# Gated linear attention and short-convolution block with gated feed-forward, eight cores

A Trainium2 kernel in raw Bass for eight cores, and a series of changes to it. Each change is traced through the code, then its result is given.

Each of eight cores normalises a 1024-token prefix and its own 1168 tokens, builds the decayed prefix state `Mt`, then runs gated linear attention, a short convolution and a gated feed-forward layer. `P.op` and `P.dma` record every instruction with read and write keys, and the ordering between engines is derived from those keys. PE fills `ps` banks, handed out by `dbank()` for many groups; ACT and DVE empty them into SBUF tiles that share one byte arena. Weights are copied from `wflat` by DMAs on the pool queue into a four-slot `ring`, with `holder` and `released` guarding slot reuse. In the prefix phase 16 units use three `Apre`/`Bpre` slots, and a list `msteps` interleaves the own-token normalisation and gate work with the 32 `Mt` matmul groups.

## The inputs

The reference program's inputs, by name, type and shape, before any split over the cores:

~~~text
x_prompt: float32 [4, 2048, 2048]
x_sample: float32 [128, 8, 2048]
state_conv: float32 [1, 128, 2, 1024]
state_gla: float32 [1, 128, 4, 256, 512]
state_ffn_conv: float32 [1, 128, 2, 5632]
meta_tokens: float32 [16, 2048]
norm_mix_g: float32 [1, 2048]
w_in: float32 [1, 2048, 13328]
conv_mix_w: float32 [1, 3, 1024]
w_conv_out: float32 [1, 1024, 2048]
w_gate_up: float32 [1, 16, 1024]
b_gate: float32 [1, 1024]
gla_norm_g: float32 [1, 512]
w_gla_out: float32 [1, 2048, 2048]
w_o: float32 [1, 2048, 2048]
norm_ffn_g: float32 [1, 2048]
w_ffn_up: float32 [1, 2048, 11264]
ffn_conv_w: float32 [1, 3, 5632]
ffn_conv_b: float32 [1, 5632]
w_ffn_down: float32 [1, 5632, 2048]
final_norm_g: float32 [2048]
~~~

## The kernel

This version passes the check below. Parts that the changes do not touch are left out, as marked.

~~~python
import contextlib
import numpy as np
import concourse.bass as bass
import concourse.mybir as mybir
from concourse.bass_utils import run_bass_kernel_spmd
F32 = mybir.dt.float32
BF16 = mybir.dt.bfloat16
AF = mybir.ActivationFunctionType
ALU = mybir.AluOpType
AX = mybir.AxisListType
D = 2048
KC = 16
DFF = 5632
FC = 44
DCV = 1024
LEAD = 16
NPO = LEAD + 1024
NS = 128
T = NPO + NS
TP = 1024
EPS = 1e-6
H0 = 14
TH = T - H0
NT_ALL = [(0, 390), (390, 389), (779, 389)]
# ... lines 25 to 27 left out
NT_PRE = [(0, 512), (512, 512)]
CH_OWN = [(0, LEAD)] + [(LEAD + i * 128, 128) for i in range(8)]
CH_PRE = [(i * 128, 128) for i in range(8)]
SAMPLE = (NPO, NS)
TILES_OWN = CH_OWN + [SAMPLE]
OUT_TILES = [(LEAD + i * 128, 128) for i in range(9)]
NSLOT = 4
SLOT = 4096
NCOL = 34
FPARTS = [12, 12, 12, 8]
NAS = 14
SR_G, SR_V, SR_C, SR_A = 0.34, 0.34, 0.30, 0.30
O_CB, O_CC, O_CH, O_Q, O_K, O_V, O_G, O_ALR, O_GA, O_GB = 0, 1024, 2048, 3072, 4096, 5120, 7168, 9216, 9232, 11280
C_GMIX, C_GFFN, C_GGLA, C_CW, C_FW, C_FB = 0, 16, 32, 36, 60, 192
NCST = 236
NOSYNC_SAME = ("pe",)
class _Op:
    __slots__ = ("eng", "fn", "deps", "sig", "sigcnt", "lane", "lanecnt", "is_dma", "ph")
    def __init__(self, eng, fn, is_dma=False, lane=None):
        self.eng = eng
        self.fn = fn
        self.deps = []
        self.sig = False
        self.sigcnt = 0
        self.lane = lane
        self.lanecnt = 0
        self.is_dma = is_dma
class Prog:
    ENGS = ("pe", "act", "dve", "pool", "sp")
    COMPUTE = ("pe", "act", "dve", "pool")
# ... lines 58 to 80 left out
    def _track(self, o, reads, writes):
        o.ph = self.phase
        deps = {}
        def add(d):
            if d is not None and d is not o:
                deps[id(d)] = d
# ... lines 87 to 109 left out
    def op(self, eng, fn, reads=(), writes=()):
        o = _Op(eng, fn)
        self._track(o, reads, writes)
        self.ops[eng].append(o)
        return o
    def dma(self, eng, fn, lane, reads=(), writes=()):
        o = _Op(eng, fn, is_dma=True, lane=lane)
        self.lane_cnt[lane] = self.lane_cnt.get(lane, 0) + 1
        o.lanecnt = self.lane_cnt[lane]
        self.lane_last[lane] = o
        self._track(o, reads, writes)
        self.ops[eng].append(o)
        return o
# ... lines 123 to 137 left out
    def emit(self):
# ... lines 139 to 154 left out
        with contextlib.ExitStack() as st:
            sem_e = {e: st.enter_context(nc.semaphore("s_" + e)) for e in self.COMPUTE}
            sem_l = {l: st.enter_context(nc.semaphore("l%d" % i)) for i, l in enumerate(lanes)}
# ... lines 158 to 203 left out
def fparts():
    out, c = [], 0
    for n in FPARTS:
        out.append((c, n))
        c += n
    return out
def ffn_order():
    parts = fparts()
    seq = []
    for p, (c0, n) in enumerate(parts):
        for q in range(n // 2):
            if p and q == 1:
                seq.append(("down", p - 1))
            seq.append(("up", p, c0 // 2 + q))
    seq.append(("down", len(parts) - 1))
    return seq
# ... lines 220 to 252 left out
def ring_slots(pl):
    out, pos = [], 0
    for (_, _, kcn, _, ncol) in pl:
        need = -(-kcn * ncol // SLOT)
        if pos % NSLOT + need > NSLOT:
            pos += NSLOT - pos % NSLOT
        out.append([(pos + q) % NSLOT for q in range(need)])
        pos += need
    return out
def plan_offsets(pl):
    offs, o = [], 0
    for (_, _, kcn, _, ncol) in pl:
        offs.append(o)
        o += 128 * kcn * ncol
    return offs, o
def build_nc(scopes=False):
# ... lines 269 to 271 left out
    def din(name, shape):
        return nc.dram_tensor(name, shape, F32, kind="ExternalInput").ap()
    def dout(name, shape):
        return nc.dram_tensor(name, shape, F32, kind="ExternalOutput").ap()
# ... lines 276 to 297 left out
    P = Prog(nc)
    P.scopes = scopes
    es = contextlib.ExitStack()
    def sb(name, shape, dt=F32):
        return es.enter_context(nc.sbuf_tensor("sb_sb_" + name, shape, dt))
    def mm(out, lhsT, rhs, start, stop, r, w):
        P.op("pe", lambda e: e.matmul(out, lhsT=lhsT, rhs=rhs, start=start, stop=stop), reads=r, writes=w)
    def tr(out, in_, ident, r, w):
        P.op("pe", lambda e: e.transpose(out, in_, ident), reads=r, writes=w)
    def act(out, in_, func, r, w, bias=None, scale=None, accum=None):
        kw = {}
        if bias is not None:
            kw["bias"] = bias
        if scale is not None:
            kw["scale"] = scale
        if accum is not None:
            kw["accum_out"] = accum
        P.op("act", lambda e: e.activation(out=out, in_=in_, func=func, **kw), reads=r, writes=w)
    def tt(out, in0, in1, op, r, w, eng="dve"):
        P.op(eng, lambda e: e.tensor_tensor(out=out, in0=in0, in1=in1, op=op), reads=r, writes=w)
    def ts(out, in0, s1, op0, r, w, s2=None, op1=None, eng="dve"):
        if op1 is None:
            P.op(eng, lambda e: e.tensor_scalar(out=out, in0=in0, scalar1=s1, scalar2=None, op0=op0), reads=r, writes=w)
        else:
            P.op(eng, lambda e: e.tensor_scalar(out=out, in0=in0, scalar1=s1, scalar2=s2, op0=op0, op1=op1),
                 reads=r, writes=w)
    def stt(out, in0, scalar, in1, op0, op1, r, w):
        P.op("dve", lambda e: e.scalar_tensor_tensor(out=out, in0=in0, scalar=scalar, in1=in1, op0=op0, op1=op1),
             reads=r, writes=w)
    def cp(out, in_, r, w, eng="dve"):
        P.op(eng, lambda e: e.tensor_copy(out=out, in_=in_), reads=r, writes=w)
    def memset(ap, val, w, eng="pool"):
        P.op(eng, lambda e: e.memset(ap, val), writes=w)
    ulane = {"n": 0}
    def dma(out, in_, lane, r=(), w=(), eng="sp"):
        if lane is None:
            ulane["n"] += 1
            lane = ("u", ulane["n"])
        P.dma(eng, lambda e: e.dma_start(out=out, in_=in_), lane=lane, reads=r, writes=w)
    ps = es.enter_context(nc.psum_tensor("ps", [128, 8, 512], F32))
# ... lines 338 to 351 left out
    PSB = lambda b: ("ps", b)
    arena_start = (nc.sbuf_base + 63) // 64 * 64
    ARF = nc.sbuf_top - arena_start - 128
    es.enter_context(nc.sbuf_tensor("sb_fence", [128, ARF // 4], F32))
    AR = (ARF - NSLOT * SLOT * 2) // 64 * 64
# ... lines 357 to 372 left out
        def __init__(self, off, limit=None):
            self.off = off
            self.limit = limit
        def __call__(self, name, shape, dt=F32, key=None, keys=None):
            nbytes = int(np.prod(shape[1:])) * (4 if dt == F32 else 2)
            o = (self.off + 63) // 64 * 64
            self.off = o + nbytes
            if self.limit is not None:
                assert self.off <= self.limit, (name, self.off, self.limit)
            return AT(name, shape, dt, o, key, keys)
    BIGB = 16 * T * 2
    R0, R1, R2 = 0, BIGB, 2 * BIGB
    HB = 4 * TH * 2
    O_MT = [R1 + (HB * (h_ + 1) + 31) // 32 * 32 for h_ in range(4)]
    O_AB = (O_MT[3] + 8192 + 63) // 64 * 64
    SMPB = 31616
    O_SMP = (AR - SMPB) // 64 * 64
# ... lines 390 to 393 left out
    NTK = ["nT"] + [("nT", i_) for i_ in range(10)]
# ... lines 395 to 397 left out
    A = tA("Ao", [128, 2, T], F32, keys=[("A", 0), ("A", 1)])
    B = tA("Bo", [128, 2, T], F32, keys=[("B", 0), ("B", 1)])
# ... lines 400 to 403 left out
    O_VS = tA.off - 4096
    rm = tA("rmo", [128, T], BF16, key="rm")
    O_LATE = tA.off
    tL = Bump(O_LATE, O_SMP)
    KE = tL("KE", [128, 2, T], BF16, keys=[("KE", 0), ("KE", 1)])
    QE = tL("QE", [128, 2, T], BF16, key="QEall")
    U = tL("U", [128, 2, 512], F32, keys=[("U", 0), ("U", 1)])
# ... lines 411 to 417 left out
    QX = [tS("QX%d" % i, [128, 2, 248], BF16, key=("QX", i)) for i in range(2)]
    KX = [tS("KX%d" % i, [128, 128], BF16, key=("KX", i)) for i in range(2)]
# ... lines 420 to 431 left out
    O_KDT = O_LATE + 8 * D * 2
    KDt = AT("KDt", [128, 8, 1024], BF16, O_KDT, keys=[("KDt", 0), ("KDt", 1)])
    O_X0 = O_KDT + 16384
    O_PU = O_AB + D * 4
# ... lines 436 to 445 left out
    osp = [AT("osp%d" % i, [16, T], BF16, O_PU + 4 * T + 2 * T * i) for i in range(2)]
    for i_, (t0, tn) in enumerate(NT_ALL):
        P.reg(("A6", i_), O_A6 + 2 * t0, O_A6 + 2 * (t0 + tn))
        for q_ in range(2):
            P.reg(("osp", q_, i_), O_PU + 4 * T + 2 * T * q_ + 2 * t0, O_PU + 4 * T + 2 * T * q_ + 2 * (t0 + tn))
    assert 8 * T <= 4 * T * 4 - D * 4
    def split3(v, kv, hi, khi, lo, klo, c0, c1):
        act(hi[0:16, c0:c1], v[0:16, c0:c1], AF.Copy, [kv], [khi])
        tt(v[0:16, c0:c1], v[0:16, c0:c1], hi[0:16, c0:c1], ALU.subtract, [kv, khi], [kv])
        cp(lo[0][0:16, c0:c1], v[0:16, c0:c1], [kv], [klo[0]])
        tt(v[0:16, c0:c1], v[0:16, c0:c1], lo[0][0:16, c0:c1], ALU.subtract, [kv, klo[0]], [kv])
        cp(lo[1][0:16, c0:c1], v[0:16, c0:c1], [kv], [klo[1]])
    def spread(dst, kd, lo, klo, order, c0, c1):
        for i_, q_ in enumerate(order):
            s_, k_ = (dst, kd) if q_ == 0 else (lo[q_ - 1], klo[q_ - 1])
            dma(dst[16 * (i_ + 1):16 * (i_ + 2), c0:c1], s_[0:16, c0:c1], None, r=[k_], w=[(kd, i_)])
    W6K = ["W6"] + [("W6", i_) for i_ in range(5)]
    def A6K(i):
        return [("A6", i)] + [(("A6", i), i_) for i_ in range(5)]
    def nTk(i):
        t0, tn = NT_ALL[i]
        return ["nT"] + [("nT", k_) for k_, (a_, n_) in enumerate(TILES_OWN) if a_ < t0 + tn and t0 < a_ + n_]
    xbo = [O_X0, O_AB, O_KDT, O_KDT + 8192, R1]
    xb = [AT("xb%d" % i, [128, D], F32, o, key=("xb", i)) for i, o in enumerate(xbo)]
    xno = [AT("xno%d" % i, [128, D], BF16, R1 + i * D * 2, key=("xno", i)) for i in range(2)]
    P.phase = "P1"
    xsrc = [(xp, t0, n) for (t0, n) in CH_PRE] + [(xo, t0, n) for (t0, n) in TILES_OWN]
    xbuf = [0, 1, 2, 3, 4, 0, 1, 4] + [i % 2 for i in range(10)]
    def load_x(i):
        if i < len(xsrc):
            src, t0, n = xsrc[i]
            dma(xb[xbuf[i]][0:n, :], src[t0:t0 + n, :], ("x", i), w=[("xb", xbuf[i])])
    load_x(0)
    dma(identf[:], ident_d, None, w=["identf"])
    dma(cst[:], cst_d, None, w=["cst"])
    load_x(1)
    dma(wg[0:16, :], wg_d[0:16, :], None, w=["wg"])
    dma(bg[:], bg_d, None, w=["bg"])
    for i_ in range(2, 5):
        load_x(i_)
    dma(maskp[:], maskp_d, None, w=["maskp"])
    dma(masks[:], masks_d, None, w=["masks"])
    dma(seqmt[:], seqmt_d, None, w=["seqmt"])
    dma(alrw[:].rearrange("p k n -> p (k n)"), walr_d, None, w=["alrw"], eng="pool")
    cp(identb[:], identf[:], ["identf"], ["identb"])
    memset(ones[:], 1.0, ["ones"], eng="dve")
    rslots = ring_slots(pl)
    wstate = {"next_dma": 0, "next_use": 0, "released": 0}
    holder = {}
    def issue_block_dma():
        i = wstate["next_dma"]
        wstate["next_dma"] += 1
        (_, _, kcn, _, ncol) = pl[i]
        n = kcn * ncol
        s = rslots[i][0]
        for q in rslots[i]:
            holder[q] = i
        src = wflat[offs[i]:offs[i] + 128 * n].rearrange("(p n) -> p n", p=128)
        for c0 in range(0, n, 2048):
            c1 = min(n, c0 + 2048)
            dma(ring[:, s * SLOT + c0:s * SLOT + c1], src[:, c0:c1], ("w", s), r=[("xb", 2 + i)] if i < 2 else [],
                w=[("ring", s + c0 // SLOT)], eng="pool")
    def prefetch():
        wstate["released"] = wstate["next_use"]
        while wstate["next_dma"] < len(pl):
            if any(holder.get(q, -1) >= wstate["released"] for q in rslots[wstate["next_dma"]]):
                break
            issue_block_dma()
    def view_block(i):
        (_, _, kcn, _, ncol) = pl[i]
        s = rslots[i][0]
        v = ring[:, s * SLOT:s * SLOT + kcn * ncol].rearrange("p (k n) -> p k n", k=kcn)
        return v, [("ring", q) for q in rslots[i]]
    def next_block():
        i = wstate["next_use"]
        if wstate["next_dma"] <= i:
            prefetch()
        wstate["next_use"] += 1
        assert wstate["next_dma"] > i
        return view_block(i)
    prefetch()
    rot3 = {"b": 0}
    def dbank():
        rot3["b"] = (rot3["b"] + 1) % 3
        return rot3["b"]
    BP, BO, BT, BS = (3, 4), 5, 6, 7
    def grp(bank, M, N, lhs, rhs, kcn, reads):
        for kc in range(kcn):
            mm(ps[0:M, bank, 0:N], lhs(kc), rhs(kc), kc == 0, kc == kcn - 1, reads, [PSB(bank)])
    def grp4(bank, M, N, lhs, rhs, reads):
        for kc in range(KC):
            j = kc % 4
            mm(ps[32 * j:32 * j + M, bank, 0:N], lhs(kc), rhs(kc), kc < 4, kc >= KC - 4, reads, [PSB(bank)])
    def sum4(bank, M, N, tmp, ktmp, out, kout):
        cp(tmp, ps[0:M, bank, 0:N], [PSB(bank)], ktmp)
        for j in range(1, 4):
            o_, k_ = (out, kout) if j == 3 else (tmp, ktmp)
            tt(o_, tmp, ps[32 * j:32 * j + M, bank, 0:N], ALU.add, ktmp + [PSB(bank)], k_)
    def cgrp(blk, rk, j, src, skeys, t0, tn, kcn=16):
        bank = dbank()
        grp(bank, 128, tn, lambda kc: blk[:, kc, j * 128:(j + 1) * 128], lambda kc: src[:, kc, t0:t0 + tn],
            kcn, rk + skeys)
        return bank
    def norm1(i, xn, kn):
        src, t0, n = xsrc[i]
        kx, x = ("xb", xbuf[i]), xb[xbuf[i]]
        act(xn[0:n], x[0:n, :], AF.Square, [kx], [kn, ("st1", i)], accum=st1[0:n, i, 0:1])
        act(st1[0:n, i, 1:2], st1[0:n, i, 0:1], AF.Ln, [("st1", i)], [("st1a", i)], scale=1.0 / D, bias=EPS)
        act(st1[0:n, i, 2:3], st1[0:n, i, 1:2], AF.Exp, [("st1a", i)], [("st1b", i)], scale=-0.5)
        ts(xn[0:n], x[0:n, :], st1[0:n, i, 2:3], ALU.mult, [kx, ("st1b", i)], [kn])
    def norm2h(xn, kn, n, dst, dkeys, half):
        bank = 6 + half
        for k8 in range(8):
            kc = half * 8 + k8
            tr(psb[:, bank, k8 * 128:k8 * 128 + n], xn[0:n, kc * 128:(kc + 1) * 128],
               identb[0:n, 0:n], [kn, "identb"], [PSB(bank)])
        gview = cst[:, C_GMIX + half * 8:C_GMIX + half * 8 + 8].unsqueeze(2).to_broadcast([128, 8, n])
        pview = psb[:, bank, 0:1024].rearrange("p (k t) -> p k t", k=8)[:, :, 0:n]
        tt(dst(half), pview, gview, ALU.mult, [PSB(bank), "cst"], dkeys)
    def pre1(i):
        norm1(i, xnp[:, i, :], ("xnp", i))
        load_x({0: 5, 1: 6, 4: 7, 5: 8, 6: 9}.get(i, 99))
    def pre2(i, half):
        hf, q = i // 4, i % 4
        norm2h(xnp[:, i, :], ("xnp", i), 128,
               lambda half: npT[:, hf, half * 8:half * 8 + 8, q * 128:(q + 1) * 128], [("npT", hf)], half)
    def own1(i):
        norm1(8 + i, xno[i % 2][:, :], ("xno", i % 2))
        load_x(8 + i + 2)
    def own2(i, half):
        t0, n = TILES_OWN[i]
        norm2h(xno[i % 2][:, :], ("xno", i % 2), n,
               lambda half: nT[:, half * 8:half * 8 + 8, t0:t0 + n], [("nT", i)], half)
    def alr_pre(hf):
        bank = dbank()
        grp4(bank, 16, 512, lambda kc: alrw[:, kc, :], lambda kc: npT[:, hf, kc, :], ["alrw", ("npT", hf)])
        al_ = alrp[0:16, hf * 512:(hf + 1) * 512]
        sum4(bank, 16, 512, al_, [("alrp", hf)], al_, [("alrp", hf)])
    units = [(hf, h, dk) for hf in range(2) for h in range(4) for dk in range(2)]
    def logit_pre(u):
        hf, h, dk = units[u]
        b, c = u % 3, 2 * h + dk
        a, bb = Apre[b], Bpre[b]
        lb = (3, 5)[u % 2]
        mm(ps[:, lb, :], wg[0:16, c * 128:(c + 1) * 128], alrp[0:16, hf * 512:(hf + 1) * 512], True, True,
           ["wg", ("alrp", hf)], [PSB(lb)])
        if hf == 0:
            memset(a[:, 0:1], 0.0, [("Ap", b)], eng="dve")
        else:
            cp(a[:, 0:1], carry[:, c:c + 1], [("carry", c)], [("Ap", b)])
        act(a[:, 1:513], ps[:, lb, :], AF.Exp, [PSB(lb), "bg"], [("Ap", b)], scale=-1.0, bias=bg[:, c:c + 1])
        act(a[:, 1:513], a[:, 1:513], AF.Ln, [("Ap", b)], [("Ap", b)], bias=1.0)
        P.op("dve", lambda e: e.tensor_tensor_scan(
            out=bb[:, 0:513], data0=ones[:], data1=a[:, 0:513], initial=0.0, op0=ALU.mult, op1=ALU.add),
            reads=[("Ap", b), "ones"], writes=[("Bp", b)])
        if hf == 0:
            cp(carry[:, c:c + 1], bb[:, 512:513], [("Bp", b)], [("carry", c)])
    def decay_pre(u):
        b = u % 3
        a, bb = Apre[b], Bpre[b]
        act(a[:, 0:512], bb[:, 0:512], AF.Exp, [("Bp", b)], [("Ap", b)], scale=-1.0 / 16)
    def kd_tr(u):
        hf, h, dk = units[u]
        b, c = u % 2, 2 * h + dk
        for q in range(4):
            tr(psb[:, 4, q * 128:(q + 1) * 128], KDp[b][:, q * 128:(q + 1) * 128], identb[:, :],
               [("KDp", b), "identb"], [PSB(4)])
        act(KDt[:, hf * 4:hf * 4 + 4, c * 128:(c + 1) * 128], psb[:, 4, 0:512].rearrange("p (q k) -> p q k", q=4),
            AF.Copy, [PSB(4)], [("KDt", hf)])
    pre1(0)
    for i_ in range(4):
        pre2(i_, 0)
        if i_ < 3:
            pre1(i_ + 1)
        pre2(i_, 1)
    ts(bg[:], bg[:], -1.0, ALU.mult, ["bg"], ["bg"])
    alr_pre(0)
    logit_pre(0)
    logit_pre(1)
    decay_pre(0)
    aux = {0: [lambda: pre1(4), lambda: pre1(5), lambda: pre2(4, 0)], 1: [lambda: pre2(4, 1)],
           2: [lambda: pre1(6), lambda: pre2(5, 0)], 3: [lambda: pre2(5, 1), lambda: pre1(7)],
           4: [lambda: pre2(6, 0)], 5: [lambda: pre2(6, 1), lambda: pre2(7, 0)],
           6: [lambda: pre2(7, 1)], 13: [lambda: own1(0)], 15: [lambda: own1(1)]}
    for u, (hf, h, dk) in enumerate(units):
        if u == 7:
            alr_pre(1)
        if u + 2 < len(units):
            if u not in (6, 7):
                logit_pre(u + 2)
            if u == 7:
                logit_pre(8)
                logit_pre(9)
        kblk, kk = view_block(h)
        bank = dbank()
        grp(bank, 128, 512, lambda kc: kblk[:, kc, dk * 128:(dk + 1) * 128], lambda kc: npT[:, hf, kc, :], 16,
            kk + [("npT", hf)])
        if u + 1 < len(units):
            decay_pre(u + 1)
        if u > 0:
            kd_tr(u - 1)
        tt(KDp[u % 2][:, :], ps[:, bank, :], Apre[u % 3][:, 0:512], ALU.mult, [PSB(bank), ("Ap", u % 3)], [("KDp", u % 2)])
        if hf == 1 and dk == 1:
            wstate["next_use"] = h + 1
            prefetch()
        for f_ in aux.get(u, []):
            f_()
    kd_tr(len(units) - 1)
    P.phase = "P2"
    def rm_init():
        memset(rm[:], 1.0, ["rm"], eng="dve")
        memset(rm[:, 0:1], 0.0, ["rm"], eng="dve")
        memset(rm[:, LEAD:NPO:128], 0.0, ["rm"], eng="dve")
        memset(rm[:, NPO:T:8], 0.0, ["rm"], eng="dve")
    def gate_steps(h):
        out = []
        def lg(dk, i):
            def f():
                t0, tn = NT_ALL[i]
                bank = dbank()
                c = 2 * h + dk
                mm(ps[:, bank, 0:tn], W6[0:96, c * 128:(c + 1) * 128], A6[0:96, t0:t0 + tn], True, True,
                   W6K + A6K(i), [PSB(bank)])
                act(A[:, dk, t0:t0 + tn], ps[:, bank, 0:tn], AF.Exp, [PSB(bank), "bg"], [("A", dk)],
                    scale=-1.0, bias=bg[:, c:c + 1])
            return f
        def s1(dk):
            def f():
                act(A[:, dk, :], A[:, dk, :], AF.Ln, [("A", dk)], [("A", dk)], bias=1.0)
                P.op("dve", lambda e: e.tensor_tensor_scan(
                    out=B[:, dk, :], data0=rm[:], data1=A[:, dk, :], initial=0.0, op0=ALU.mult, op1=ALU.add),
                    reads=[("A", dk), "rm"], writes=[("B", dk)])
            return f
        def s2(dk):
            def f():
                act(A[:, dk, :], B[:, dk, :], AF.Exp, [("B", dk)], [("A", dk)], scale=1.0 / 16)
                act(B[:, dk, :], B[:, dk, :], AF.Exp, [("B", dk)], [("B", dk)], scale=-1.0 / 16)
                cp(dl[h % 2][:, dk, 0:1], B[:, dk, LEAD - 1:LEAD], [("B", dk)], [("dl", h % 2)])
                cp(dl[h % 2][:, dk, 1:9], B[:, dk, LEAD + 127:NPO:128], [("B", dk)], [("dl", h % 2)])
                cp(dls[h % 3][:, dk, :], B[:, dk, NPO + 7:T:8], [("B", dk)], [("dls", h % 3)])
            return f
        for dk in range(2):
            out += [lg(dk, 0), lg(dk, 1)]
        for dk in range(2):
            out += [lg(dk, 2), s1(dk)]
        out += [s2(0), s2(1)]
        return out
    def alr_own(i):
        t0, tn = NT_ALL[i]
        bank = dbank()
        grp4(bank, 16, tn, lambda kc: alrw[:, kc, :], lambda kc: nT[:, kc, t0:t0 + tn], ["alrw"] + nTk(i))
        al_ = alr[0:16, t0:t0 + tn]
        sum4(bank, 16, tn, al_, ["alr"], al_, ["alr"])
        split3(alr, "alr", A6, ("A6", i), osp, [("osp", 0, i), ("osp", 1, i)], t0, t0 + tn)
        spread(A6, ("A6", i), osp, [("osp", 0, i), ("osp", 1, i)], [1, 2, 0, 1, 0], t0, t0 + tn)
    msteps = []
    for i_ in range(10):
        msteps.append([lambda i=i_: own2(i, 0)])
        msteps.append([lambda i=i_: own2(i, 1)] + ([lambda i=i_: own1(i + 2)] if i_ + 2 < 10 else []))
    base_ = len(msteps)
    msteps[8].append(rm_init)
    for i_, k_ in ((2, 10), (1, 7), (0, 4)):
        msteps.insert(base_ - 20 + 2 * k_, [lambda i=i_: alr_own(i)])
    def w_split():
        split3(wg, "wg", W6, "W6", wsp, [("wsp", 0), ("wsp", 1)], 0, 1024)
        spread(W6, "W6", wsp, [("wsp", 0), ("wsp", 1)], [0, 0, 1, 1, 2], 0, 1024)
    msteps[base_ - 11].append(w_split)
    msteps += [[f_] for f_ in gate_steps(0)]
    for _r in range(2):
        for f_ in msteps.pop(0):
            f_()
    for m in range(32):
        dc, kh = m // 2, m % 2
        bank = dbank()
        grp(bank, 128, 512, lambda tl: xnp[:, tl, dc * 128:(dc + 1) * 128], lambda tl: KDt[:, tl, kh * 512:(kh + 1) * 512],
            8, [("xnp", t_) for t_ in range(8)] + [("KDt", 0), ("KDt", 1)])
        for q in range(2):
            h = 2 * kh + q
            gm = cst[:, C_GMIX + dc:C_GMIX + dc + 1]
            if kh == 0:
                act(Mt[h][:, dc, :], ps[:, bank, q * 256:(q + 1) * 256], AF.Copy, [PSB(bank), "cst"], [("Mt", h)], scale=gm)
            else:
                ts(Mt[h][:, dc, :], ps[:, bank, q * 256:(q + 1) * 256], gm, ALU.mult, [PSB(bank), "cst"], [("Mt", h)])
        for _r in range(2 if len(msteps) > 32 - m else 1):
            if msteps:
                for f_ in msteps.pop(0):
                    f_()
    while msteps:
        for f_ in msteps.pop(0):
            f_()
    P.phase = "P3"
    dma(gnb[:], gnb_d, None, w=["gnb"])
    sv_ = seqmt[:, :].rearrange("p (g j r) -> p g j r", g=2, j=2)
    tt(seqpt[:, :].rearrange("p (g r) -> p g r", g=2), sv_[:, :, 0, :], sv_[:, :, 1, :], ALU.add, ["seqmt"], ["seqpt"])
    for i_ in range(2):
        memset(QX[i_][:], 0.0, [("QX", i_)], eng="dve")
    def ep_a(n, obank, b):
        act(ogs[b][0:n, :], ps[0:n, obank, :], AF.Square, [PSB(obank)], [("og", b), ("ost", b)], accum=ost[0:n, b, 0:1])
        act(ost[0:n, b, 1:2], ost[0:n, b, 0:1], AF.Ln, [("ost", b)], [("ost1", b)], scale=1.0 / 512, bias=EPS)
        act(ost[0:n, b, 2:3], ost[0:n, b, 1:2], AF.Exp, [("ost1", b)], [("ost2", b)], scale=-0.5)
    def ep_og(n, obank, b):
        stt(ogs[b][0:n, :], ps[0:n, obank, :], ost[0:n, b, 2:3], gnb[0:n, :], ALU.mult, ALU.mult,
            [PSB(obank), ("ost2", b), "gnb"], [("og", b)])
    def ep_b(h, t0, n, b):
        for c in range(4):
            tr(psb[:, BT, c * 128:c * 128 + n], ogs[b][0:n, c * 128:(c + 1) * 128], identb[0:n, 0:n],
               [("og", b), "identb"], [PSB(BT)])
        f = max(0, H0 - t0)
        pview = psb[:, BT, 0:512].rearrange("p (c t) -> p c t", c=4)[:, :, f:n]
        ov = ogT[:, 4 * h:4 * h + 4, t0 + f - H0:t0 + n - H0]
        tt(ov, pview, ov, ALU.mult, [PSB(BT), ("ogT", h)], [("ogT", h)])
    smp = {"n": 0, "ready": 0, "loaded": 0, "ep": None}
    def smp_ep(force=False):
        if smp["ep"] is None:
            return
        h, k = smp["ep"]
        if k > 0 and not force:
            smp["ep"] = (h, k - 1)
            return
        ep_b(h, NPO, 128, 1)
        smp["ep"] = None
    def smp_pair(n):
        i = n % 16
        p_, dk = i // 2, i % 2
        g, r = p_ // 4, p_ % 4
        return n // 16, i, p_, dk, 2 * g, r, [8 * g + r, 8 * g + 4 + r]
    def smp_load(n):
        if n < 64 and n == smp["loaded"]:
            h, i, p_, dk, q0, r, ss = smp_pair(n)
            dma(S0[n % 3][:, :, :], sgla[ss[0]:ss[1] + 1:4, h, dk].rearrange("j p n -> p j n"), ("s0", n % 3),
                w=[("S0", n % 3)])
            smp["loaded"] = n + 1
    def smp_prep(n):
        h, i, p_, dk, q0, r, ss = smp_pair(n)
        st, b = h % 3, n % 2
        cp(QX[b][:, :, 120:128],
           QEs[st][:, dk, :].rearrange("p (q t) -> p q t", q=4)[:, q0:q0 + 2, 8 * r:8 * r + 8],
           [("QEs", st)], [("QX", b)])
        ts(KX[b][:, :], kTs[st][:, dk * 128:(dk + 1) * 128], seqpt[:, p_:p_ + 1], ALU.mult,
           [("kTs", st), "seqpt"], [("KX", b)])
        act(S0b[b][:, :, :], S0[n % 3][:, :, :], AF.Copy, [("S0", n % 3)], [("S0b", b)])
    def smp_step():
        n = smp["n"]
        if n >= 64 or smp["ready"] <= n // 16:
            return False
        h, s, p_, dk, q0, r, ss = smp_pair(n)
# ... lines 792 to 821 left out
    def smp_tick(rate):
        smp_ep()
        acc["v"] += rate
        while acc["v"] >= 1.0:
            acc["v"] -= 1.0
            smp_step()
    def qkeys(t0, n):
        return [("QE", i) for i, (a_, b_) in enumerate(NT_ALL) if a_ < t0 + n and t0 < a_ + b_] + ["QEall"]
# ... lines 830 to 856 left out
    NCHS = len(CH_OWN) + 1
# ... lines 858 to 885 left out
        def smp_kd():
            cp(QEs[st][:, :, :], QE[:, :, NPO:T], qkeys(NPO, NS), [("QEs", st)])
            for dk in range(2):
                tt(kds[:, dk, :].rearrange("p (s t) -> p s t", s=16),
                   KE[:, dk, NPO:T].rearrange("p (s t) -> p s t", s=16),
                   dls[st][:, dk, :].unsqueeze(2).to_broadcast([128, 16, 8]), ALU.mult,
                   [("KE", dk), ("dls", st)], ["kds"])
        def smp_tr():
            for dk in range(2):
                tr(psb[:, BT, dk * 128:(dk + 1) * 128], kds[:, dk, :], identb[:, :], ["kds", "identb"], [PSB(BT)])
            act(kTs[st][:, :], psb[:, BT, 0:256], AF.Copy, [PSB(BT)], [("kTs", st)])
        def smp_sc():
            for dk in range(2):
                mm(ps[:, BT, 0:128], KE[:, dk, NPO:T], QE[:, dk, NPO:T], dk == 0, dk == 1,
                   [("KE", dk)] + qkeys(NPO, NS), [PSB(BT)])
            tt(atts[st][:, :], ps[:, BT, 0:128], masks[:, :], ALU.mult, [PSB(BT), "masks"], [("atts", st)])
# ... lines 902 to 904 left out
        def f(blk, rk, j, c, i):
            t0, tn = NT14[i]
            bank = cgrp(blk, rk, j, nT, NTK, t0, tn)
            act(ogT[:, 4 * h + c, t0 - H0:t0 - H0 + tn], ps[:, bank, 0:tn], AF.Silu, [PSB(bank)], [("ogT", h)])
# ... lines 909 to 915 left out
    def K_groups(h):
        blk, rk = next_block()
        for dk in range(2):
            for i, (t0, tn) in enumerate(NT_ALL):
                bank = cgrp(blk, rk, dk, nT, NTK, t0, tn)
                tt(KE[:, dk, t0:t0 + tn], ps[:, bank, 0:tn], A[:, dk, t0:t0 + tn], ALU.mult,
                   [PSB(bank), ("A", dk)], [("KE", dk)])
                yield
        prefetch()
    def Q_groups(h):
        blk, rk = next_block()
        for i, (t0, tn) in enumerate(NT_ALL):
            for dk in range(2):
                bank = cgrp(blk, rk, dk, nT, NTK, t0, tn)
                stt(QE[:, dk, t0:t0 + tn], ps[:, bank, 0:tn], 1.0 / 16, B[:, dk, t0:t0 + tn], ALU.mult, ALU.mult,
                    [PSB(bank), ("B", dk)], [("QE", i)])
                yield
        prefetch()
# ... lines 934 to 997 left out
    LU = NPO - H0
# ... lines 999 to 1005 left out
    MB = 16 * TH * 2
    O5 = R2 + MB
    O_CB = (O5 + 4 * TH * 2 + 4 * 64 + 63) // 64 * 64
    cbuc = AT("cbuc", [128, 8, TH], BF16, O_CB, keys=[("cbuc", c) for c in range(8)])
    CBK = [("cbuc", c) for c in range(8)]
    assert O_CB + 8 * TH * 2 <= O_SMP, (O_CB, O_SMP)
    dma(stl[:, :], sconv, None, w=["stl"])
    def conv3(dst, src, LP, wcol, key_src, key_dst):
        regs = [(src[:, 0:LP + 2], dst[:, 0:LP], LP, None),
                (src[:, LP + 2:LP + 162].rearrange("p (s t) -> p s t", s=16),
                 dst[:, LP:LP + NS].rearrange("p (s t) -> p s t", s=16), 8, 16)]
        for (sv, dv, L, ns) in regs:
            def sl(k):
                return sv[:, k:k + L] if ns is None else sv[:, :, k:k + L]
            ts(dv, sl(0), cst[:, wcol:wcol + 1], ALU.mult, [key_src, "cst"], [key_dst])
            stt(dv, sl(1), cst[:, wcol + 1:wcol + 2], dv, ALU.mult, ALU.add, [key_src, "cst", key_dst], [key_dst])
            stt(dv, sl(2), cst[:, wcol + 2:wcol + 3], dv, ALU.mult, ALU.add, [key_src, "cst", key_dst], [key_dst])
    tick4 = {"ci": 0}
    def tick(r):
        if tick4["ci"] < NCHS:
            chain_step(3, tick4["ci"])
            tick4["ci"] += 1
        else:
            smp_tick(r)
# ... lines 1030 to 1071 left out
    NTH = [(t0 - H0, tn) for (t0, tn) in NT14]
# ... lines 1073 to 1081 left out
    O_CT = (t5.off + 63) // 64 * 64
# ... lines 1083 to 1105 left out
    ZSZ = D * 4
    ZOFF = [R1, R1 + ZSZ, 55872, 55872 + ZSZ]
    O_Z4 = (O_CT + 4 * TH + 63) // 64 * 64
    ZOFF += [O_Z4 + ZSZ * i for i in range(5)]
    O_XN = O_Z4 + 5 * ZSZ
    z = [AT("z%d" % i, [128, D], F32, o, key=("z", i)) for i, o in enumerate(ZOFF)]
    def load_z(i):
        t0, n = OUT_TILES[i]
        dma(z[i][:, :], xo[t0:t0 + n, :], ("z", i), w=[("z", i)])
# ... lines 1115 to 1144 left out
    def bank_of(nb):
        b = rot["b"] % nb
        rot["b"] += 1
        return b
    def norm6_a(k):
        n, zt, kz, i0 = TILES6[k]
        b = k % 2
        kst = ("st6", k)
        P.op("dve", lambda e: e.tensor_reduce(out=st6[0:n, k, 4:5], in_=st6[0:n, k, 0:4], op=ALU.add, axis=AX.X),
             reads=[kst], writes=[("st6b", k)])
        act(st6[0:n, k, 5:6], st6[0:n, k, 4:5], AF.Ln, [("st6b", k)], [("st6c", k)], scale=1.0 / D, bias=EPS)
        act(st6[0:n, k, 6:7], st6[0:n, k, 5:6], AF.Exp, [("st6c", k)], [("st6d", k)], scale=-0.5)
        act(xn[b][0:n, :], zt[0:n, :], AF.Copy, [kz, ("st6d", k)], [("xn", b)], scale=st6[0:n, k, 6:7])
# ... lines 1158 to 1190 left out
    O_ACT = R2
    actb = AT("actb", [128, NAS, 1152], BF16, O_ACT, keys=[("actb", i) for i in range(NAS)])
    O_F = O_ACT + NAS * 1152 * 2
# ... lines 1194 to 1198 left out
    LG = 1024
# ... lines 1200 to 1207 left out
    GCT = [(0, 383), (383, 768), (768, 1152)]
    for q, (a_, b_) in enumerate(GCT):
        P.reg(("gc", q), o_ + a_ * 4, o_ + b_ * 4)
    NP = max(FPARTS)
# ... lines 1212 to 1217 left out
    def load_spg(p):
        if p < len(parts):
            c0, n = parts[p]
            dma(spg[p % 2][:, 0:n, :], sffn[:, c0:c0 + n, :], ("spg", p % 2), w=[("spg", p % 2)])
    NTA = [(t0 - H0, tn) for (t0, tn) in NT16]
    def group(bank, blk, rk, j, kcn, kc_src, src, src_keys, t0, tn):
        for kc in range(kcn):
            mm(ps[:, bank, 0:tn], blk[:, kc, j * 128:(j + 1) * 128], src[:, kc, t0:t0 + tn],
               kc == 0, kc == kcn - 1, rk + src_keys, [PSB(bank)])
    def n2k(t0, tn):
        return ["n2T"] + [("n2T", k) for k, (n, _, _, i0) in enumerate(TILES6) if i0 < t0 + tn and t0 < i0 + n]
    def a_grp(blk, rk, j, i, nb=8):
        t0, tn = NTA[i]
        bank = bank_of(nb)
        group(bank, blk, rk, j, 16, None, n2T, n2k(t0, tn), t0, tn)
        act(a_sb[j][:, i * 384:i * 384 + tn], ps[:, bank, 0:tn], AF.Copy, [PSB(bank)], [("a_sb", j)])
    def up(p, c2, first=False):
# ... lines 1235 to 1252 left out
        def conv_t(j, c, i):
# ... lines 1254 to 1260 left out
            for (sv, dv, L, smp_) in regs:
                def sl(k):
                    return sv[:, :, k:k + L] if smp_ else sv[:, k:k + L]
                ts(dv, sl(0), cst[:, wc:wc + 1], ALU.mult, rk_, [("gc", i)])
                stt(dv, sl(1), cst[:, wc + 1:wc + 2], dv, ALU.mult, ALU.add, rk_ + [("gc", i)], [("gc", i)])
                stt(dv, sl(2), cst[:, wc + 2:wc + 3], dv, ALU.mult, ALU.add, rk_ + [("gc", i)], [("gc", i)])
        def silu_t(j, c, i):
            a_, b_ = GCT[i]
            act(gc[:, a_:b_], gc[:, a_:b_], AF.Silu, [("gc", i), "cst"], [("gc", i)], bias=cst[:, C_FB + c:C_FB + c + 1])
            tt(actb[:, c % NAS, a_:b_], gc[:, a_:b_], a_sb[j][:, a_:b_], ALU.mult,
               [("gc", i), ("a_sb", j)], [("actb", c % NAS)])
        prev = None
        for j in range(2):
            c = 2 * c2 + j
            cl = c - c0
            gts = gte[j][:, LG + 2:LG + 162].rearrange("p (s t) -> p s t", s=16)
            cp(gts[:, :, 0:2], spg[pb][:, cl, :].rearrange("p (s r) -> p s r", s=16), [("spg", pb)], [("gte", j, 2)])
            for i, (t0, tn) in enumerate(NTH):
# ... lines 1279 to 1285 left out
                conv_t(j, c, i)
                if prev is not None:
                    silu_t(*prev)
                prev = (j, c, i)
# ... lines 1290 to 1292 left out
        prefetch()
        if 2 * c2 + 2 == c0 + n:
            dma(o_ffn[:, c0:c0 + n, :], gcol[pb][:, 0:n, :], ("oc", pb), r=[("gcol", pb)])
            load_spg(p + 2)
    def down_k(blk, rk, p, ti, bank, k0, k1):
        c0, n = parts[p]
        for kc in range(k0, k1):
            s = (c0 + kc) % NAS
            mm(ps[:, bank, :], actb[:, s, ti * 128:(ti + 1) * 128], blk[:, kc, :],
               kc == 0, kc == n - 1, rk + [("actb", s)], [PSB(bank)])
    def down_mm(blk, rk, p, ti, g, last, bank=None):
        n = parts[p][1]
        if bank is None:
            bank = bank_of(8)
            down_k(blk, rk, p, ti, bank, 0, n)
        else:
            down_k(blk, rk, p, ti, bank, n - 1, n)
        zs = z[ti][:, g * 512:(g + 1) * 512]
        if not last:
            tt(zs, zs, ps[:, bank, :], ALU.add, [("z", ti), PSB(bank)], [("z", ti)])
            return
        tt(zs, zs, ps[:, bank, :], ALU.add, [("z", ti), PSB(bank)], [("zb", ti, g)])
        act(junk[:, :], zs, AF.Square, [("zb", ti, g)], ["junk", ("st8", ti)], accum=st8[:, ti, g:g + 1])
    def final_a(ti):
        P.op("dve", lambda e: e.tensor_reduce(out=st8[:, ti, 4:5], in_=st8[:, ti, 0:4], op=ALU.add, axis=AX.X),
             reads=[("st8", ti)], writes=[("st8b", ti)])
        act(st8[:, ti, 5:6], st8[:, ti, 4:5], AF.Ln, [("st8b", ti)], [("st8c", ti)], scale=1.0 / D, bias=EPS)
        act(st8[:, ti, 6:7], st8[:, ti, 5:6], AF.Exp, [("st8c", ti)], [("st8d", ti)], scale=-0.5)
    def final_b(ti, halves=(0, 1)):
        for hf in halves:
            zs = z[ti][:, hf * 1024:(hf + 1) * 1024]
            stt(zs, zs, st8[:, ti, 6:7], gfin[:, hf * 1024:(hf + 1) * 1024], ALU.mult, ALU.mult,
                [("zb", ti, 2 * hf), ("zb", ti, 2 * hf + 1), ("st8d", ti), "gfin"], [("zf", ti, hf)])
            dma(y[ti * 128:(ti + 1) * 128, hf * 1024:(hf + 1) * 1024], zs, None, r=[("zf", ti, hf)])
    load_spg(0)
    load_spg(1)
    for item in ffn_order():
        if item[0] == "up":
            up(item[1], item[2], first=(item[2] == 0))
            continue
        p = item[1]
        if p < len(parts) - 1:
            for g in range(4):
                blk, rk = next_block()
                for ti in range(9):
                    down_mm(blk, rk, p, ti, g, False)
                prefetch()
        else:
            dma(gfin[:, :], gfin_d, None, w=["gfin"])
            for g in range(1):
                blk, rk = next_block()
                held = []
                if g == 0:
                    for ti in range(4):
                        held.append(bank_of(8))
                        down_k(blk, rk, p, ti, held[ti], 0, parts[p][1] - 1)
                for ti in range(9):
                    down_mm(blk, rk, p, ti, g, True, held[ti] if ti < len(held) else None)
                prefetch()
            rest = [next_block() for _ in range(3)]
            for ti in range(9):
                for g in range(1, 4):
                    down_mm(rest[g - 1][0], rest[g - 1][1], p, ti, g, True)
                    if g == 1 and ti >= 1:
                        final_a(ti - 1)
                if ti >= 1:
                    final_b(ti - 1, (0, 1) if ti < 8 else (0,))
            final_a(8)
            final_b(7, (1,))
            final_b(8)
    P.emit()
    es.close()
    return nc
_NC_CACHE = {}
def _layout_block(Wm, kc0, kcn, col0, ncol):
    sub = Wm[kc0 * 128:(kc0 + kcn) * 128, col0:col0 + ncol]
    return np.ascontiguousarray(sub.reshape(kcn, 128, ncol).transpose(1, 0, 2)).reshape(128, kcn * ncol)
def kernel(x_prompt, x_sample, state_conv, state_gla, state_ffn_conv, meta_tokens,
           norm_mix_g, w_in, conv_mix_w, w_conv_out, w_gate_up, b_gate, gla_norm_g,
           w_gla_out, w_o, norm_ffn_g, w_ffn_up, ffn_conv_w, ffn_conv_b, w_ffn_down,
           final_norm_g):
    f32 = np.float32
    A_ = lambda a: np.asarray(a, dtype=f32)
    x_prompt, x_sample = A_(x_prompt), A_(x_sample)
    mats = {"w_in": A_(w_in)[0], "w_conv_out": A_(w_conv_out)[0], "w_gla_out": A_(w_gla_out)[0],
            "w_o": A_(w_o)[0], "w_ffn_up": A_(w_ffn_up)[0], "w_ffn_down": A_(w_ffn_down)[0]}
    pl = weight_plan()
    offs, nw = plan_offsets(pl)
    wflat = np.empty(nw, dtype=f32)
    for (name, kc0, kcn, col0, ncol), o in zip(pl, offs):
        wflat[o:o + 128 * kcn * ncol] = _layout_block(mats[name], kc0, kcn, col0, ncol).reshape(-1)
    wg = np.ascontiguousarray(A_(w_gate_up)[0])
    walr = _layout_block(mats["w_in"], 0, 16, O_ALR, 16)
    def pp(v, nch):
        return np.ascontiguousarray(A_(v).reshape(nch, 128).T)
# ... lines 1388 to 1402 left out
    masks = maskp * same
    seqmt = (seq[:, None] == np.arange(16)[None, :]).astype(f32)
    gnb = np.ascontiguousarray(np.broadcast_to(A_(gla_norm_g)[0][None, :], (128, 512)))
    bgc = pp(b_gate[0], 8)
    meta = A_(meta_tokens)
    in_maps = []
    for c in range(8):
# ... lines 1410 to 1412 left out
        xp_c = hp_pad[base:base + TP][::-1]
        own = hp_pad[base + TP:base + TP + NPO]
        xo_c = np.concatenate([own, x_sample[16 * c:16 * c + 16].reshape(NS, D)], axis=0)
        in_maps.append({
            "xo": np.ascontiguousarray(xo_c), "xp": np.ascontiguousarray(xp_c), "wflat": wflat,
            "wg": wg, "sgla": np.ascontiguousarray(A_(state_gla)[0, 16 * c:16 * c + 16].reshape(16, 4, 2, 128, 512)),
            "sconv": np.ascontiguousarray(A_(state_conv)[0, 16 * c:16 * c + 16].reshape(32, DCV)),
            "sffn": np.ascontiguousarray(A_(state_ffn_conv)[0, 16 * c:16 * c + 16].reshape(32, FC, 128).transpose(2, 1, 0)),
            "cst": cst, "gfin": gfin, "ident": ident, "maskp": maskp, "masks": masks,
            "seqmt": seqmt, "bg": bgc, "walr": walr, "gnb": gnb,
        })
    if _NC_CACHE.get("prep_only"):
# ... lines 1425 to 1451 left out
~~~

## The check

Each version is built for the chip and then run in the instruction-level simulator with its race detector on. The run must end, and the outputs must be finite and agree with the reference within bounds. A version can fail by a data race (a PSUM bank conflict among them), a semaphore race, a deadlock, NaN or inf, wrong values, a read of memory that it has not written, or a refusal by the build. The simulator fills memory that was never written with NaN and refuses most reads of bytes that still belong to an earlier tile.

## Change 1, to the kernel above

~~~diff
--- before.py
+++ after.py
@@ -503,7 +503,7 @@
         src = wflat[offs[i]:offs[i] + 128 * n].rearrange("(p n) -> p n", p=128)
         for c0 in range(0, n, 2048):
             c1 = min(n, c0 + 2048)
-            dma(ring[:, s * SLOT + c0:s * SLOT + c1], src[:, c0:c1], ("w", s), r=[("xb", 2 + i)] if i < 2 else [],
+            dma(ring[:, s * SLOT + c0:s * SLOT + c1], src[:, c0:c1], ("w", s), r=[("xb", 3)] if i == 1 else [],
                 w=[("ring", s + c0 // SLOT)], eng="pool")
     def prefetch():
         wstate["released"] = wstate["next_use"]
@@ -614,9 +614,9 @@
             AF.Copy, [PSB(4)], [("KDt", hf)])
     pre1(0)
     for i_ in range(4):
-        pre2(i_, 0)
         if i_ < 3:
             pre1(i_ + 1)
+        pre2(i_, 0)
         pre2(i_, 1)
     ts(bg[:], bg[:], -1.0, ALU.mult, ["bg"], ["bg"])
     alr_pre(0)
~~~

The change removes the ("xb", 2) read from the first weight block's ring DMAs, keeps ("xb", 3) for the second, and emits pre1(i_ + 1) before pre2(i_, 0). Two things are to be checked: whether the first block's ring DMAs need no ordering from ("xb", 2), and whether pre1(i_ + 1), with its load_x, leaves intact everything that pre2(i_, 0) and later norms read.

`issue_block_dma` copies `src`, a slice of `wflat`, into `ring[:, s * SLOT + c0:s * SLOT + c1]` and writes `("ring", s + c0 // SLOT)`; neither operand lies in `xb[2]`. At the first `prefetch()` `holder` is empty, so `holder.get(q, -1)` gives -1, below `released` 0, and block 0's slot has no earlier reader. Its first readers, the matmuls of units 0 and 1, list the ring keys in `kk`. The removed read only delayed the copy behind a token load; no byte depended on it. Block 1 keeps its key, since 2 + 1 is 3.

`pre1(i_ + 1)` writes row `i_ + 1` of `xnp` and `st1`. `pre2(i_, 0)` reads `xnp[:, i_, :]` and writes bank 6 and `npT`, so the two share no row. For `pre1(2)` and `pre1(3)` the table yields 99, past the 18 entries of `xsrc`; of the three moved calls only `pre1(1)` loads, tile 6 into `xb[1]`. That DMA writes `("xb", 1)` after `norm1(1)` has listed it as read, and the next norm on that buffer is `norm1(6)`. `norm1(2)` and `norm1(3)` use `xb[2]` and `xb[3]`, which this load leaves alone.

Verdict: it passes the check.

Result: the version passed the check.

## Change 2, to the kernel above

This one passes the check and is taken as given; a later change starts from it.

~~~diff
--- before.py
+++ after.py
@@ -619,27 +619,36 @@
             pre1(i_ + 1)
         pre2(i_, 1)
     ts(bg[:], bg[:], -1.0, ALU.mult, ["bg"], ["bg"])
+    def rm_init():
+        memset(rm[:], 1.0, ["rm"], eng="dve")
+        memset(rm[:, 0:1], 0.0, ["rm"], eng="dve")
+        memset(rm[:, LEAD:NPO:128], 0.0, ["rm"], eng="dve")
+        memset(rm[:, NPO:T:8], 0.0, ["rm"], eng="dve")
+    def w_split():
+        split3(wg, "wg", W6, "W6", wsp, [("wsp", 0), ("wsp", 1)], 0, 1024)
+        spread(W6, "W6", wsp, [("wsp", 0), ("wsp", 1)], [0, 0, 1, 1, 2], 0, 1024)
     alr_pre(0)
-    logit_pre(0)
-    logit_pre(1)
-    decay_pre(0)
-    aux = {0: [lambda: pre1(4), lambda: pre1(5), lambda: pre2(4, 0)], 1: [lambda: pre2(4, 1)],
-           2: [lambda: pre1(6), lambda: pre2(5, 0)], 3: [lambda: pre2(5, 1), lambda: pre1(7)],
+    aux = {0: [lambda: pre1(4), lambda: pre1(5)], 1: [lambda: pre2(4, 0)], 2: [lambda: pre2(4, 1), lambda: pre1(6)],
+           3: [lambda: pre2(5, 0), lambda: pre2(5, 1), lambda: pre1(7)],
            4: [lambda: pre2(6, 0)], 5: [lambda: pre2(6, 1), lambda: pre2(7, 0)],
-           6: [lambda: pre2(7, 1)], 13: [lambda: own1(0)], 15: [lambda: own1(1)]}
+           6: [lambda: pre2(7, 1)], 10: [rm_init], 13: [lambda: own1(0)], 15: [lambda: own1(1), w_split]}
     for u, (hf, h, dk) in enumerate(units):
         if u == 7:
             alr_pre(1)
-        if u + 2 < len(units):
-            if u not in (6, 7):
-                logit_pre(u + 2)
-            if u == 7:
-                logit_pre(8)
-                logit_pre(9)
+        if u + 2 < len(units) and u not in (0, 6, 7):
+            logit_pre(u + 2)
         kblk, kk = view_block(h)
         bank = dbank()
         grp(bank, 128, 512, lambda kc: kblk[:, kc, dk * 128:(dk + 1) * 128], lambda kc: npT[:, hf, kc, :], 16,
             kk + [("npT", hf)])
+        if u == 0:
+            logit_pre(0)
+            logit_pre(1)
+            decay_pre(0)
+            logit_pre(2)
+        elif u == 7:
+            logit_pre(8)
+            logit_pre(9)
         if u + 1 < len(units):
             decay_pre(u + 1)
         if u > 0:
@@ -703,13 +712,8 @@
         msteps.append([lambda i=i_: own2(i, 0)])
         msteps.append([lambda i=i_: own2(i, 1)] + ([lambda i=i_: own1(i + 2)] if i_ + 2 < 10 else []))
     base_ = len(msteps)
-    msteps[8].append(rm_init)
     for i_, k_ in ((2, 10), (1, 7), (0, 4)):
         msteps.insert(base_ - 20 + 2 * k_, [lambda i=i_: alr_own(i)])
-    def w_split():
-        split3(wg, "wg", W6, "W6", wsp, [("wsp", 0), ("wsp", 1)], 0, 1024)
-        spread(W6, "W6", wsp, [("wsp", 0), ("wsp", 1)], [0, 0, 1, 1, 2], 0, 1024)
-    msteps[base_ - 11].append(w_split)
     msteps += [[f_] for f_ in gate_steps(0)]
     for _r in range(2):
         for f_ in msteps.pop(0):
@@ -722,7 +726,7 @@
         for q in range(2):
             h = 2 * kh + q
             gm = cst[:, C_GMIX + dc:C_GMIX + dc + 1]
-            if kh == 0:
+            if kh == 0 or dc % 2:
                 act(Mt[h][:, dc, :], ps[:, bank, q * 256:(q + 1) * 256], AF.Copy, [PSB(bank), "cst"], [("Mt", h)], scale=gm)
             else:
                 ts(Mt[h][:, dc, :], ps[:, bank, q * 256:(q + 1) * 256], gm, ALU.mult, [PSB(bank), "cst"], [("Mt", h)])
~~~

## Change 3, on top of change 2

This one passes the check and is taken as given; a later change starts from it.

~~~diff
--- before.py
+++ after.py
@@ -661,11 +661,6 @@
             f_()
     kd_tr(len(units) - 1)
     P.phase = "P2"
-    def rm_init():
-        memset(rm[:], 1.0, ["rm"], eng="dve")
-        memset(rm[:, 0:1], 0.0, ["rm"], eng="dve")
-        memset(rm[:, LEAD:NPO:128], 0.0, ["rm"], eng="dve")
-        memset(rm[:, NPO:T:8], 0.0, ["rm"], eng="dve")
     def gate_steps(h):
         out = []
         def lg(dk, i):
~~~

## Change 4, on top of change 3

~~~diff
--- before.py
+++ after.py
@@ -1312,13 +1312,12 @@
             return
         tt(zs, zs, ps[:, bank, :], ALU.add, [("z", ti), PSB(bank)], [("zb", ti, g)])
         act(junk[:, :], zs, AF.Square, [("zb", ti, g)], ["junk", ("st8", ti)], accum=st8[:, ti, g:g + 1])
-    def final_a(ti):
+    def final(ti):
         P.op("dve", lambda e: e.tensor_reduce(out=st8[:, ti, 4:5], in_=st8[:, ti, 0:4], op=ALU.add, axis=AX.X),
              reads=[("st8", ti)], writes=[("st8b", ti)])
         act(st8[:, ti, 5:6], st8[:, ti, 4:5], AF.Ln, [("st8b", ti)], [("st8c", ti)], scale=1.0 / D, bias=EPS)
         act(st8[:, ti, 6:7], st8[:, ti, 5:6], AF.Exp, [("st8c", ti)], [("st8d", ti)], scale=-0.5)
-    def final_b(ti, halves=(0, 1)):
-        for hf in halves:
+        for hf in range(2):
             zs = z[ti][:, hf * 1024:(hf + 1) * 1024]
             stt(zs, zs, st8[:, ti, 6:7], gfin[:, hf * 1024:(hf + 1) * 1024], ALU.mult, ALU.mult,
                 [("zb", ti, 2 * hf), ("zb", ti, 2 * hf + 1), ("st8d", ti), "gfin"], [("zf", ti, hf)])
@@ -1352,13 +1351,9 @@
             for ti in range(9):
                 for g in range(1, 4):
                     down_mm(rest[g - 1][0], rest[g - 1][1], p, ti, g, True)
-                    if g == 1 and ti >= 1:
-                        final_a(ti - 1)
                 if ti >= 1:
-                    final_b(ti - 1, (0, 1) if ti < 8 else (0,))
-            final_a(8)
-            final_b(7, (1,))
-            final_b(8)
+                    final(ti - 1)
+            final(8)
     P.emit()
     es.close()
     return nc
~~~

The change merges final_a and final_b into one final(ti), called once per tile after the next tile's down_mm calls, with final(8) last. Two things are to be checked: whether all four sums in st8[:, ti, 0:4] are written before the tensor_reduce reads them, and whether each half of z[ti] is scaled once, after its zb writes, before its DMA to y.

In `down_mm` with `last` true, each call ends in a Square that writes `st8[:, ti, g:g + 1]` under `("st8", ti)`. The g = 0 sums of all nine tiles are emitted in the earlier loop, and g = 1, 2, 3 of a tile in its own iteration. `final(ti - 1)` comes after tile ti's three calls, and `final(8)` after the loop. At each call the tile's four Squares are already emitted, all on ACT, which the Trainium skill's PSUM page gives as a strict FIFO. The reduce lists `("st8", ti)`, so it follows them.

`final` is called for tiles 0 to 7 inside the loop and 8 after it; two halves each make 18 scalings and 18 DMAs. Each `stt` lists `("zb", ti, 2 * hf)`, `("zb", ti, 2 * hf + 1)` and `("st8d", ti)`. The last key chains through Exp, Ln and the reduce to the Squares, so the in-place scaling also follows their reads of z. The `y` DMA lists `("zf", ti, hf)`, which that `stt` writes. Later `down_mm` calls address later tiles, so each half is scaled once and then stored.

Verdict: it passes the check.

Result: the version passed the check.

## Change 5, to the kernel above

~~~diff
--- before.py
+++ after.py
@@ -702,18 +702,7 @@
     for i_ in range(10):
         msteps.append([lambda i=i_: own2(i, 0)])
         msteps.append([lambda i=i_: own2(i, 1)] + ([lambda i=i_: own1(i + 2)] if i_ + 2 < 10 else []))
-    base_ = len(msteps)
-    msteps[8].append(rm_init)
-    for i_, k_ in ((2, 10), (1, 7), (0, 4)):
-        msteps.insert(base_ - 20 + 2 * k_, [lambda i=i_: alr_own(i)])
-    def w_split():
-        split3(wg, "wg", W6, "W6", wsp, [("wsp", 0), ("wsp", 1)], 0, 1024)
-        spread(W6, "W6", wsp, [("wsp", 0), ("wsp", 1)], [0, 0, 1, 1, 2], 0, 1024)
-    msteps[base_ - 11].append(w_split)
-    msteps += [[f_] for f_ in gate_steps(0)]
-    for _r in range(2):
-        for f_ in msteps.pop(0):
-            f_()
+    msteps += [[lambda i=i_: alr_own(i)] for i_ in range(3)] + [[f_] for f_ in gate_steps(0)]
     for m in range(32):
         dc, kh = m // 2, m % 2
         bank = dbank()
@@ -735,8 +724,6 @@
             f_()
     P.phase = "P3"
     dma(gnb[:], gnb_d, None, w=["gnb"])
-    sv_ = seqmt[:, :].rearrange("p (g j r) -> p g j r", g=2, j=2)
-    tt(seqpt[:, :].rearrange("p (g r) -> p g r", g=2), sv_[:, :, 0, :], sv_[:, :, 1, :], ALU.add, ["seqmt"], ["seqpt"])
     for i_ in range(2):
         memset(QX[i_][:], 0.0, [("QX", i_)], eng="dve")
     def ep_a(n, obank, b):
~~~

The change appends the alr_own steps after the own2 steps, removes the rm_init and w_split steps and the two step groups run before the m loop, and deletes the seqpt addition. Two things are to be checked: whether rm and W6 are written before the scan in s1 and the matmul in lg read them, and whether seqpt is written before smp_prep reads it.

`msteps` now holds 20 own2 entries, three `alr_own` entries and ten gate steps, 33 in all. The first gate step, `lg(0, 0)`, has index 23. At m = 0 two entries are popped, since 33 > 32, and one at each later m, so `lg(0, 0)` runs at m = 22. Its matmul takes `W6[0:96, c * 128:(c + 1) * 128]` as weights. The writes to `W6` were `split3(wg, "wg", W6, ...)` and the five DMAs of `spread(W6, ...)`, both inside `w_split`, which the diff deletes together with its step. `A6` is ready from `alr_own(0)`, but `W6K` has no producer left to wait for, so the matmul reads memory that was never written.

The same place has a second fault: `rm_init` is still defined but no longer called, and the scan in `s1(0)` reads `rm` at index 28, after `lg` has supplied its A rows. At the other place the addition that filled `seqpt` is gone, and `smp_prep` uses `seqpt[:, p_:p_ + 1]` in its KX multiply; that is P3 work, after the m loop. `W6` is met first.

Verdict: it reads memory that it has not written, or goes out of bounds.

Result: the version read memory that it had not written, or went out of bounds.

~~~text
RuntimeError: Attempt to read data for sbuf tensor a10_W6_53 (id: 30) accessed memory that's uninitialized
~~~
